# A change to a kernel

A Trainium2 kernel in Tile. Each change is traced through the code before it is run; then its result is given, and at the end why.

## The inputs

From the reference program:

~~~python
D_MODEL = 1024
BATCH = 1
SEQ = 256
DEPTH = 2
GRID_W = 64
CTX_LEN = 256
D_CONV = 512
CONV_K = 31
D_SSD = 512
SSD_HEADDIM = 64
SSD_HEADS = D_SSD // SSD_HEADDIM
SSD_GROUPS = 2
SSD_STATE = 128
SSD_CONV_K = 5
SSD_CHUNK = 128
D_BC = SSD_GROUPS * SSD_STATE
D_XBC = D_SSD + 2 * D_BC
D_MIX = D_CONV + D_SSD
D_IN = 2 * D_CONV + D_SSD + D_XBC + 2 * SSD_HEADS
MOE_GROUPS = 4
MOE_PER_GROUP = 4
N_EXPERTS = MOE_GROUPS * MOE_PER_GROUP
MOE_TOPK = 2
EXPERT_FF = 256
RMS_EPS = 1e-6
LN_EPS = 1e-5
DEPTH_2 = 4
CHUNK = 64
N_MIXERS = 3
EPS = 1e-6
N_FOX = (DEPTH_2 + 2) // 3
N_S5 = (DEPTH_2 + 1) // 3
N_POOL = DEPTH_2 // 3
FOX_HEADS = 16
FOX_HEAD_DIM = D_MODEL // FOX_HEADS
Q_BLOCK = 128
FOX_IN = 3 * D_MODEL + FOX_HEADS
FORGET_BIAS_CENTER = 3.0
S5_GROUP = 16
S5_GROUPS = D_MODEL // S5_GROUP
S5_STATE = 64
S5_DT_MIN = 1e-3
S5_DT_MAX = 1e-1
POOL_WINDOWS = (2, 4, 8, 16)
POOL_GROUPS = len(POOL_WINDOWS)
POOL_WIDTH = D_MODEL // POOL_GROUPS
F32 = jnp.float32
def setup_inputs(seed=0):
    out = dict(first_inputs(seed))
    for name, value in second_inputs(seed + 1).items():
        if name != "x":
            out[name + "_2"] = value
    return out
def setup_inputs(seed=0):
    import zlib
    import numpy as np
    out = dict(_drawn_inputs(seed))
    spreads = {}
    factors = {'g_mix': 3.019,
     'conv_ln_g': 5.606,
     'conv_ln_b': 5.427,
     'ssd_conv_b': 7.797,
     'd_skip': 64.0,
     'ssd_norm_g': 8.363,
     'b_router_group': 39.857,
     'b_router_expert': 27.828,
     's5_a_re_2': 64.0,
     's5_b_re_2': 2.92,
     's5_b_im_2': 2.849,
     's5_c_re_2': 2.9,
     's5_c_im_2': 2.858,
     'pool_b_2': 8.0,
     'g_ffn': 4.906,
     'conv_b': 2.727}
    for name, (base, spread) in spreads.items():
        noise = np.random.default_rng([zlib.crc32(name.encode()), seed]).standard_normal(out[name].shape)
        drawn = base * np.exp(spread * noise) if base else spread * noise
        out[name] = jnp.asarray(drawn.astype(out[name].dtype))
    for name, factor in factors.items():
        out[name] = (out[name] * factor).astype(out[name].dtype)
    return out
~~~

## The kernel

This version passes the check below. Parts that the changes do not touch are left out, as marked.

~~~python
from contextlib import ExitStack
import concourse.bass as bass
import concourse.tile as tile
from concourse import mybir
from concourse._compat import with_exitstack
F32 = mybir.dt.float32
F32R = mybir.dt.float32r
I32 = mybir.dt.int32
BF16 = mybir.dt.bfloat16
AF = mybir.ActivationFunctionType
ALU = mybir.AluOpType
AX = mybir.AxisListType
PSUM = bass.MemoryType.PSUM
P = 128
D = 1024
KC = D // P
# ... lines 17 to 20 left out
class Net:
# ... lines 22 to 26 left out
    def mm(self, out, a, b, start, stop):
        self.nc.tensor.matmul(out, a, b, start=start, stop=stop, skip_group_check=True)
    def mm3(self, out, wh, wl, xh, xl, start, stop):
        self.mm(out, wh, xh, start, False)
        self.mm(out, wh, xl, False, False)
        self.mm(out, wl, xh, False, stop)
    def split(self, hi, lo, src, lo_eng=None):
        self.nc.scalar.activation(hi, src, AF.Copy)
        (lo_eng or self.nc.vector).tensor_tensor(lo, src, hi.bitcast(F32), op=ALU.subtract)
    def wpool(self, c, raw, w):
        self.wp = c.enter_context(self.tc.tile_pool(name="weights", bufs=1))
        self.wbufs = raw, w
    def raw(self, src, a, n):
        r = self.wp.tile([P, a, n], F32, name="raw", tag="raw", bufs=self.wbufs[0])
        self.nc.sync.dma_start(r, src)
        return r
    def piece(self, src, shape, lo_eng=None, pool=None, n=2):
        p, n = (pool, n) if pool else (self.wp, self.wbufs[1])
        wh = p.tile([P] + shape, F32R, name="wh", tag="wh", bufs=n)
        wl = p.tile([P] + shape, F32R, name="wl", tag="wl", bufs=n)
        self.split(wh, wl, src, lo_eng)
        return wh, wl
    def consts(self):
# ... lines 50 to 58 left out
        cp = self.c1p
# ... lines 60 to 88 left out
    def columns(self, name, parts, q):
        nc = self.nc
        n = sum(r for _, r in parts)
        t = self.tmp.tile([n, P], F32, name="colraw", tag="colraw", bufs=2)
        at = 0
        for ap, r in parts:
            q.dma_start(t[at:at + r], ap)
            at += r
        ps = self.pm.tile([P, n], F32, name="colps", tag="mm")
        nc.tensor.transpose(ps, t, self.ident[:n, :n])
        o = self.c1p.tile([P, n], F32, name=name)
        nc.vector.tensor_copy(o, ps)
        return o
    def rstd(self, r, ps, n, eps=0):
        self.nc.scalar.activation(r, ps, AF.Sqrt, bias=self.eps[:, eps:eps + 1], scale=1.0 / n)
        self.nc.vector.reciprocal(r, r)
    def block1(self):
        nc, tc, i = self.nc, self.tc, self.i
        with ExitStack() as c1:
            self.wpool(c1, 5, 3)
            self.c1p = c1.enter_context(tc.tile_pool(name="consts1", bufs=1))
            self.consts()
            self.big = c1.enter_context(tc.tile_pool(name="big", bufs=1))
            self.hs = [self.x, self.big.tile([P, KC, T], F32, name="hc")]
# ... lines 113 to 118 stand in the diff
                    self.tmp = c2.enter_context(tc.tile_pool(name="tmp", bufs=1))
                    self.pm = c2.enter_context(tc.tile_pool(name="pm", bufs=8, space=PSUM))
                    self.mmtag, self.t2b = "mm", 5
                    if l == 0:
# ... lines 123 to 125 left out
    def load_x(self):
        nc, i = self.nc, self.i
        c16 = self.tmp.tile([16, P], F32, name="c16")
        nc.scalar.dma_start(c16[0:8], i["c"].rearrange("a (k p) -> (a k) p", p=P))
        nc.scalar.dma_start(c16[8:16], i["c_ctx"].rearrange("(k p) -> k p", p=P))
        ps = self.pm.tile([P, 16], F32, name="c16p", tag="mm")
        nc.tensor.transpose(ps, c16, self.ident[:16, :16])
# ... lines 133 to 147 stand in the diff
            for s in range(2):
                for j in range(2):
                    nc.tensor.transpose(ps[:, 2 * s + j], xr[s][:, j, k * P:(k + 1) * P], self.ident)
# ... lines 151 to 160 stand in the diff
        m = lambda n: i[n][l].rearrange("k (c p) -> (k c) p", p=P)
        p1 = self.columns(f"pv{l}", [(v("b_ada"), 48), (v("g_mix"), 8), (v("g_ffn"), 8), (v("conv_b"), 4),
                                     (v("conv_ln_g"), 4), (v("conv_ln_b"), 4), (v("ssd_conv_b"), 8),
                                     (v("ssd_norm_g"), 4)], q)
# ... lines 165 to 169 left out
        cp = self.c1p
        dsk = cp.tile([P, 4], F32, name=f"dsk{l}")
        for e in range(2):
            q.dma_start(dsk[64 * e:64 * e + 64],
                        i["d_skip"][l].rearrange("(a c e) -> a e c", e=2, a=1)[:, e].broadcast_to([64, 4]))
        dtb = cp.tile([P, 16], F32, name=f"dtb{l}")
        q.dma_start(dtb, i["dt_bias"][l].rearrange("(a d) h -> a (d h)", a=1).broadcast_to([P, 16]))
        al = cp.tile([P, 16], F32, name=f"al{l}")
        q.dma_start(al, i["a_log"][l].rearrange("(a d) h -> a (d h)", a=1).broadcast_to([P, 16]))
        r.update(dsk=dsk, dtb=dtb, a=al)
        self.PV[l] = r
# ... lines 181 to 223 stand in the diff
    def vec(self, l, v, k, s):
        return self.AD[l][:, 8 * v + k, s:s + 1]
    def ssq_begin(self, streams):
        self.ssq, self.ssn = self.pm.tile([P, streams * T], F32, name="ssq", tag="mm"), streams
    def ssq_add(self, k):
        n = self.ssn * T
        sq = self.tmp.tile([P, n], F32, name="sq", tag="t2", bufs=self.t2b)
        for s in range(self.ssn):
            self.nc.scalar.activation(sq[:, s * T:s * T + T], self.hs[s][:, k], AF.Square)
        self.mm(self.ssq, self.ones, sq, k == 0, k == KC - 1)
    def ssq_end(self):
        r = self.rs1 = self.rsn[0][:, :2 * T] if self.ssn == 2 else self.rsn[1]
        self.nc.scalar.activation(r, self.ssq, AF.Sqrt, bias=self.eps[:, 0:1], scale=1.0 / D)
        self.nc.vector.reciprocal(r, r)
    def modulated(self, l, which, streams, out_f=None, each=None):
# ... lines 239 to 241 left out
        xh = self.b16("xh")
        xl = self.b16("xl")
        for k in range(KC):
            t = self.tmp.tile([P, n], F32, name="nrm", tag="t2", bufs=self.t2b)
# ... lines 246 to 252 stand in the diff
            if each:
                each(k, xh, xl)
        return xh, xl
    def b16(self, name, dt=F32R, shape=None):
        return self.big.tile(shape or [P, KC, 2 * T], dt, name=name, tag="b16", bufs=5)
    def mixer(self, l):
        nc, i = self.nc, self.i
        last = l == 1
        NS = 1 if last else 2
        NX = T * NS
        win = i["w_in"][l].rearrange("(k p) n -> p k n", p=P)
        wdr = self.raw(win[:, :, 2560:2576], KC, 16)
        wd = self.wp.tile([P, KC, 32], F32R, name="wd32", tag="wh", bufs=self.wbufs[1])
        self.split(wd[:, :, 0:16], wd[:, :, 16:32], wdr)
        rug = [self.raw(win[:, :, at:at + 256], KC, 256) for at in (0, 512)]
        w0 = [self.piece(r[:, :, 0:P], [KC, P]) for r in rug]
        p0 = [self.pm.tile([P, NX], F32, name="proj", tag="mm") for _ in range(2)]
        pt = self.pm.tile([32, 4 * P], F32, name="tmw", tag="mm")
        def first(k, xh, xl):
            self.mm(pt, wd[:, k], xh[:, k], k == 0, False)
            self.mm(pt, wd[:, k], xl[:, k], False, k == KC - 1)
# ... lines 274 to 277 left out
        pd = self.turned(pt, 16, 4, self.pm, self.tmp, "mm")
# ... lines 279 to 282 left out
        nc.scalar.activation(a, pv["a"], AF.Exp)
        nc.vector.tensor_scalar(a, a, -1.0, None, op0=ALU.mult)
        nc.vector.tensor_tensor(dt, pd[:, :, 0:16], bc(pv["dtb"]), op=ALU.add)
# ... lines 286 to 294 stand in the diff
        convs = []
        def conv(n):
            while n and convs:
                if next(convs[0], self) is self:
                    convs.pop(0)
                else:
# ... lines 301 to 308 stand in the diff
                rug = [self.raw(win[:, :, at:at + 256], KC, 256) for at in (256, 768)]
            pu, pg = p0 if c == 0 else [proj(*self.piece(r[:, :, b * P:b * P + P], [KC, P]), NX) for r in rug]
            convs.append(self.conv31(l, c, self.gated(c, pu, pg, NS), cz, NS))
            step(4)
        rows = self.decays(dta, NS)
        xbc = self.b16("xbc", F32)
        xdt = self.b16("xdt", F32)
        for a in range(4):
            r = self.raw(win[:, :, 1536 + 256 * a:1792 + 256 * a], KC, 256)
            for b in range(2):
                c = 2 * a + b
                ns = 1 if last and c >= 6 else 2
                ps = proj(*self.piece(r[:, :, b * P:b * P + P], [KC, P]), ns * T)
                self.conv5(l, c, ps, xbc, ns)
                step(5)
        for a in range(2):
            r = self.raw(win[:, :, 1024 + 256 * a:1280 + 256 * a], KC, 256)
            for b in range(2):
                ps = proj(*self.piece(r[:, :, b * P:b * P + P], [KC, P]), NX)
# ... lines 328 to 331 left out
        if not last:
            self.params(1, nc.gpsimd)
        ssq = self.pm.tile([P, NX], F32, name="ssq", tag="mm")
        self.ssd(l, xbc, xdt, cz, dt, dta, rows, NS, ssq, conv, self.conv_norm(l, cz, NX))
        mh = self.b16("mh")
        ml = self.b16("ml")
        r = self.tmp.tile([P, NX], F32, name="rstd", tag="rstd", bufs=1)
# ... lines 339 to 344 stand in the diff
            if k0 == 0:
                if m % 2 == 0:
                    ws["raw"] = self.raw(wo[:, :, P * m:P * m + 256], KC, 256)
                ws[m] = self.piece(ws["raw"][:, :, m % 2 * P:m % 2 * P + P], [KC, P])
# ... lines 349 to 354 stand in the diff
            nc.vector.scalar_tensor_tensor(xbc[:, k, :NX], xbc[:, k, :NX], pv["snorm"][:, k:k + 1], r, op0=ALU.mult, op1=ALU.mult)
            self.split(mh[:, 4 + k, :NX], ml[:, 4 + k, :NX], xbc[:, k, :NX])
        self.ssq_begin(NS)
        for m in range(KC):
            wout(m, 4 if m < 3 else 0, KC)
            for s in range(NS):
                sl = slice(s * T, s * T + T)
                o = self.hs[s][:, m]
                nc.vector.scalar_tensor_tensor(o, ps[m][:, sl], self.vec(l, 2, m, s), o, op0=ALU.mult, op1=ALU.add)
# ... lines 364 to 367 left out
    def turned(self, ps, n, TC, pm, tmp, tag):
        nc = self.nc
        o = tmp.tile([2 * n, TC * P], F32, name="tmo", tag="t2", bufs=self.t2b)
        nc.scalar.copy(o, ps)
        pt = pm.tile([P, TC, 2 * n], F32, name="tmt", tag=tag)
        for j in range(TC):
            nc.tensor.transpose(pt[:, j], o[:, j * P:j * P + P], self.ident[:2 * n, :2 * n])
# ... lines 375 to 381 stand in the diff
        nc.vector.tensor_scalar(u, e, 1.0, None, op0=ALU.add)
        nc.scalar.activation(g, u, AF.Ln)
        nc.vector.tensor_scalar(m, u, 1.0, None, op0=ALU.is_equal)
# ... lines 385 to 390 left out
    def gated(self, c, pu, pg, NS):
        nc = self.nc
        sg = self.tmp.tile([P, NS * T], F32, name="sg", tag="t2", bufs=self.t2b)
# ... lines 394 to 410 left out
    def conv31(self, l, c, v, cz, NS):
# ... lines 412 to 417 left out
        if c < 2:
            v4 = vp.rearrange("p (r w) -> p r w", r=4)
            o = x.rearrange("p (r w) -> p r w", r=4)
            for k in range(31):
                ops[0].append((o, v4[:, :, k:k + 64], k))
        else:
            for d in (0, -3, -2, -1, 1, 2, 3):
                a, b = max(0, -64 * d), min(T, T - 64 * d)
                ops[0].append((x[:, a:b], vp[:, a + 64 * d:b + 64 * d], 15 + d))
        if NS == 2:
            for k in range(31):
                ops[1].append((cz[:, c, T:2 * T], vc[:, k:k + T], k))
        for n in range(31):
            for o in ops:
                if n < len(o):
                    dst, src, k = o[n]
                    if n == 0:
                        nc.vector.tensor_scalar(dst, src, w(k), bias, op0=ALU.mult, op1=ALU.add)
                    else:
                        nc.vector.scalar_tensor_tensor(dst, src, w(k), dst, op0=ALU.mult, op1=ALU.add)
            yield
    def conv5(self, l, c, ps, xbc, ns):
        nc, pv = self.nc, self.PV[l]
        xr = self.tmp.tile([P, ns, T + 4], F32, name="xr", tag="t2", bufs=self.t2b)
        nc.gpsimd.memset(xr[:, :, 0:2], 0.0)
        nc.gpsimd.memset(xr[:, :, T + 2:T + 4], 0.0)
        nc.scalar.activation(xr[:, :, 2:T + 2], ps.rearrange("p (s t) -> p s t", s=ns), AF.Copy)
        y = self.tmp.tile([P, ns, T], F32, name="c5", tag="t2", bufs=self.t2b)
        w = lambda k: pv["sconv_w"][:, k, c:c + 1]
        nc.vector.tensor_scalar(y, xr[:, :, 0:T], w(0), pv["sconv_b"][:, c:c + 1], op0=ALU.mult, op1=ALU.add)
        for k in range(1, 5):
            nc.vector.scalar_tensor_tensor(y, xr[:, :, k:k + T], w(k), y, op0=ALU.mult, op1=ALU.add)
        nc.scalar.activation(xbc[:, c, :ns * T], y, AF.Silu)
    def conv_norm(self, l, cz, NX):
        nc, pv = self.nc, self.PV[l]
        t = lambda n: self.tmp.tile([P, NX], F32, name=n, tag="t2", bufs=self.t2b)
        pm = self.pm.tile([P, NX], F32, name="mu", tag="mm")
# ... lines 455 to 457 left out
        nc.scalar.activation(mu, pm, AF.Copy, scale=1.0 / 512)
# ... lines 459 to 461 left out
        ps = self.pm.tile([P, NX], F32, name="ssq", tag="mm")
# ... lines 463 to 470 left out
        self.rstd(r, ps, 512, eps=1)
# ... lines 472 to 477 left out
    def decays(self, dta, NS):
        nc, tmp, pm = self.nc, self.tmp, self.pm
        def parts(t, src):
            nc.gpsimd.memset(t.bitcast(F32), 0.0)
            nc.scalar.activation(t[0:16], src, AF.Copy)
            nc.vector.tensor_tensor(t[32:48], src, t[0:16].bitcast(F32), op=ALU.subtract)
        rows = []
        for s in range(NS):
# ... lines 486 to 488 left out
            rows.append(tmp.tile([P, 2, 2, P], F32R, name="rt", tag="rt", bufs=2))
            parts(rows[s], pr)
# ... lines 491 to 495 left out
        ef = tmp.tile([16, 2, T], F32, name="ef", tag="t2", bufs=self.t2b)
# ... lines 497 to 504 left out
        for q in range(2):
            nc.scalar.activation(cols[:, q], pc[:, q], AF.Copy, scale=1.0 if q else -1.0)
        return rows, erow, cols
    def scaled(self, j, xbc, xdt, dt):
        nc = self.nc
        hd = lambda t: t.rearrange("p (h d) -> p h d", d=64)
        pt = self.pm.tile([P, 512], F32, name="ptx", tag="mm")
        for c in range(4):
            nc.tensor.transpose(pt[:, c * P:c * P + P], xbc[:, c, j * P:j * P + P], self.ident)
        for d in range(2):
            nc.vector.tensor_tensor(hd(xdt[:, 2 * j + d]), hd(pt), dt[:, j, 8 * d:8 * d + 8, None].to_broadcast([P, 8, 64]), op=ALU.mult)
    def ssd(self, l, xbc, xdt, cz, dt, dta, rows, NS, ssq, conv, cnorm):
        nc, pv, tmp, pm = self.nc, self.PV[l], self.tmp, self.pm
        RT, erow, cols = rows
        hd = lambda t: t.rearrange("p (h d) -> p h d", d=64)
        xd = lambda j, d: xdt[:, 2 * j + d]
        st = self.b16("st", F32)
# ... lines 522 to 524 left out
        es = self.b16("es", F32, [P, 4, 6, P])
        def states():
# ... lines 527 to 537 left out
            for j in (2, 3):
                pt = pm.tile([P, 512], F32, name="ptx", tag="mm")
                js = slice(j * P, j * P + P)
                for c in range(4):
                    nc.tensor.transpose(pt[:, c * P:c * P + P], xbc[:, c, js], self.ident)
                for d in range(2):
                    nc.vector.tensor_tensor(hd(xw[:, j - 2, d]), hd(pt), wst[:, j - 2, 8 * d:8 * d + 8, None].to_broadcast([P, 8, 64]), op=ALU.mult)
# ... lines 545 to 547 left out
                nc.scalar.activation(bt[:, j - 2], pb, AF.Copy)
                yield
            for d in range(2):
                ph = pm.tile([P, 512], F32, name="ph", tag="mm")
                for g in range(2):
                    gs = slice(g * T, g * T + T)
                    for j in range(2):
                        self.mm(ph[:, gs], bt[:, j, g], xw[:, j, d, gs], j == 0 and g == 0, j == 1)
                nc.scalar.activation(h0[:, d], ph, AF.Copy)
                yield
        def finish(s, c):
            sl = slice(s * T, s * T + T)
            y = xbc[:, c, sl]
            nc.gpsimd.tensor_tensor(y, y, cz[:, 4 + c, sl], op=ALU.mult)
            sq = tmp.tile([P, T], F32, name="sq", tag="t2", bufs=self.t2b)
            nc.scalar.activation(sq, y, AF.Square)
            return lambda: self.mm(ssq[:, sl], self.ones, sq, c == 0 and s == NS - 1, c == 3)
        def carry(c):
            y, cT = xbc[:, c, 0:T], xbc[:, 6 + c // 2, 0:T]
            pz = pm.tile([P, 2, T], F32, name="pz", tag="mm")
            eA = tmp.tile([P, 2, T], F32, name="eA", tag="t2", bufs=self.t2b)
            for e in range(2):
# ... lines 570 to 573 left out
                hs = slice(64 * e, 64 * e + 64)
                nc.scalar.activation(eA[hs], pA[hs], AF.Copy)
# ... lines 576 to 581 left out
        def head(n, s, c, e):
# ... lines 583 to 603 left out
                pys[s, c] = pm.tile([P, T], F32, name="py", tag="mm")
# ... lines 605 to 611 left out
            if e:
                y = xbc[:, c, s * T:s * T + T]
                nc.vector.scalar_tensor_tensor(y, y, pv["dsk"][:, c:c + 1], py, op0=ALU.mult, op1=ALU.add)
                later.append((s, c))
        live, n, before = [], 0, states()
        todo = [(s, c, e) for s in reversed(range(NS)) for c in range(4) for e in range(2)]
        half = len(todo) // 2
        sums = []
        while todo or live or later:
            if todo:
                live.insert(0, head(n, *todo.pop(0)))
            live = [g for g in live if next(g, self) is not self]
            while sums:
                sums.pop(0)()
            if next(before, self) is self and later:
                s, c = later.pop(0)
                if s == 0:
                    carry(c)
                sums.append(finish(s, c))
            if n < half:
                conv(8)
            elif n == half:
# ... lines 634 to 640 stand in the diff
            f()
        for _ in cnorm:
            pass
    def moe(self, l, cap):
        nc, tc, i = self.nc, self.tc, self.i
        NS = 2 if l == 0 else 1
        NT, TC = NS * T, 2 * NS
        FAR = 1 << 20
        with ExitStack() as c2:
            self.t2b = 3
            tmp = self.tmp = c2.enter_context(tc.tile_pool(name="etmp", bufs=1))
            dr = c2.enter_context(tc.tile_pool(name="edram", bufs=1, space=bass.MemoryType.DRAM))
            td = dr.tile([NT, D], F32, name="td")
            yd = dr.tile([2 * NT, D], F32, name="yd")
# ... lines 655 to 657 left out
            self.mmtag = "py"
            wg = [i[n][l].rearrange("e (k p) f -> e p k f", p=P) for n in ("w_gate", "w_up")]
            wdn = i["w_down"][l].rearrange("e (f p) n -> e p f n", p=P)
            xh, xl, pos, sel, comb, kk = self.route(l, NS, NT, TC, td, tmp, pe)
            slots = self.slots(cap, TC, pos, sel, comb, kk, tmp, pe, FAR)
            xy = self.b16("xy", F32, [P, 4, D])
            nc.gpsimd.memset(xy[:, 0:2], 0.0)
            next(slots)
            gt = self.b16("gt", F32R, [P, 2, 2, KC, P])
            idx = {}
            def gather(e):
                gidx, _, _ = self.slot[e // 4]
# ... lines 670 to 673 left out
            for e in range(N_EXP):
                gather(e)
                if e == 0:
                    over = self.overflow(cap, TC, pos, sel, comb, kk, tmp, pe, od, wd, FAR)
                if e % 4 == 1:
                    next(slots, None)
                gh, gl = self.gathered(xy[:, e % 2], gt[:, e % 2], cap, pe)
                _, sidx, wcol = self.slot[e // 4]
                q = slice(e % 4, e % 4 + 1)
# ... lines 683 to 689 stand in the diff
                    wc = tmp.tile([P, TC], F32, name="wc")
                    for dst, src in ((oc, od), (wc, wd)):
                        nc.sync.dma_start(dst, src[:, bass.ds(e, 1)].rearrange("(j p) a -> p (j a)", p=P), allow_slow_non_contiguous=True)
                    one = lambda a: a[bass.ds(e, 1)].rearrange("a p k f -> p (a k) f")
                    for j in range(TC):
                        js = slice(j * P, j * P + P)
                        self.expert(lambda k: xh[:, k, js], lambda k: xl[:, k, js], P, one(wg[0]), one(wg[1]), one(wdn),
                                    wc[:, j:j + 1], oc[:, j:j + 1], yd, NT, tmp, pe, xy[:, 2 + j % 2])
            self.combine(l, NS, TC, yd, tmp, pe)
    def gathered(self, t, o, cap, pe):
        nc = self.nc
        gh, gl = o[:, 0], o[:, 1]
        for b in range(2):
# ... lines 703 to 706 left out
            s = slice(4 * b, 4 * b + 4)
            self.split(gh[:, s, :cap], gl[:, s, :cap], px[:, :, :cap])
        return [gh[:, :, :cap], gl[:, :, :cap]]
    def expert(self, xh, xl, n, wg, wu, wd, wcol, sidx, yd, NT, tmp, pe, y):
        nc = self.nc
        r = [self.raw(wg, KC, 256), self.raw(wu, KC, 256)]
        rd = self.raw(wd, 2, D)
        gu = pe.tile([P, 2, 256], F32, name="gu", bufs=2)
        for b in range(2):
            for q in range(2):
                wh, wl = self.piece(r[q][:, 4 * b:4 * b + 4], [4, 256])
                for kk in range(4):
                    k = 4 * b + kk
                    self.mm(gu[:n, q], xh(k), wh[:, kk], k == 0 and q == 0, False)
                    self.mm(gu[:n, q], xh(k), wl[:, kk], False, False)
                    self.mm(gu[:n, q], xl(k), wh[:, kk], False, k == KC - 1)
# ... lines 723 to 730 left out
        self.split(hh[:, :, :n], hl[:, :, :n], ph[:, :, :n])
        py = pe.tile([P, 2, 512], F32, name="py", bufs=1)
        for f in range(2):
            wh, wl = self.piece(rd[:, f], [D])
            for q in range(2):
                qs = slice(512 * q, 512 * q + 512)
                self.mm(py[:n, q], hh[:, f, :n], wh[:, qs], f == 0, False)
                self.mm(py[:n, q], hh[:, f, :n], wl[:, qs], False, False)
                self.mm(py[:n, q], hl[:, f, :n], wh[:, qs], False, f == 1)
        nc.scalar.activation(y[:n], py[:n].rearrange("p a b -> p (a b)"), AF.Copy, scale=wcol[:n])
        nc.gpsimd.indirect_dma_start(out=yd, out_offset=bass.IndirectOffsetOnAxis(ap=sidx[:n], axis=0), in_=y[:n], in_offset=None,
                                     bounds_check=2 * NT - 1, oob_is_err=False)
    def first_max(self, v, n, tmp, shape):
        nc = self.nc
        m = tmp.tile([P] + shape[:-1], F32, name=n + "m")
        o = tmp.tile([P] + shape, F32, name=n + "o")
        o1 = tmp.tile([P] + shape[:-1], F32, name=n + "1")
        b = lambda t: t[:, :, None].to_broadcast([P] + shape)
        nc.vector.tensor_reduce(m, v, axis=AX.X, op=ALU.max)
        nc.vector.tensor_tensor(o, v, b(m), op=ALU.is_equal)
        nc.vector.tensor_tensor(o, o, self.desc[:, None, :].to_broadcast([P] + shape), op=ALU.mult)
# ... lines 752 to 771 stand in the diff
        def each(k, xh, xl):
            pt = pr.tile([P, TC, P], F32, name="xt", tag="px", bufs=2)
            for j in range(TC):
                nc.tensor.transpose(pt[:, j], f[:, k, j * P:j * P + P], self.ident)
# ... lines 776 to 787 stand in the diff
        t1 = lambda n: tmp.tile([P, TC], F32, name=n)
        t4 = lambda n: tmp.tile([P, TC, 4], F32, name=n)
        t16 = lambda n: tmp.tile([P, TC, 16], F32, name=n)
# ... lines 791 to 800 left out
        _, gp = softmax(g, gm, "g")
# ... lines 802 to 821 left out
        sel, kk, comb = t16("sel"), t16("kk"), t16("comb")
# ... lines 823 to 827 left out
        for dst, src in ((sel, s4), (kk, o2), (comb, w4)):
            nc.vector.tensor_tensor(q16(dst), src[:, :, None, :].to_broadcast([P, TC, 4, 4]), o44, op=ALU.mult)
# ... lines 830 to 833 left out
            for jj in range(j):
                self.mm(pp[:, j], self.onesb, selb[:, jj], jj == 0, False)
            self.mm(pp[:, j], self.LTb, selb[:, j], j == 0, True)
# ... lines 837 to 843 stand in the diff
        G = N_EXP // 4
        c = tmp.tile([P, TC, N_EXP, 7], BF16, name="rc")
        ip = tmp.tile([P, 1], I32, name="ip")
# ... lines 847 to 851 left out
        nc.vector.tensor_copy(c[:, :, :, 3], kk)
# ... lines 853 to 858 left out
        pm = tmp.tile([P, TC, N_EXP], F32, name="pm1")
        nc.vector.scalar_tensor_tensor(pm, pos, 1.0, sel, op0=ALU.add, op1=ALU.mult)
        nc.vector.tensor_scalar(pm, pm, 1.0, None, op0=ALU.subtract)
        sl = tmp.tile([P, P], I32, name="sli")
        nc.gpsimd.iota(sl, pattern=[[1, P]], base=0, channel_multiplier=0)
        slf = tmp.tile([P, P], F32, name="slf")
        nc.gpsimd.tensor_copy(slf, sl)
        self.slot = []
        for g in range(4):
            gs = slice(G * g, G * g + G)
# ... lines 869 to 888 left out
            self.slot.append((gidx, sidx, wcol))
            yield
    def overflow(self, cap, TC, pos, sel, comb, kk, tmp, pr, od, wd, FAR):
# ... lines 892 to 904 left out
        nc.vector.tensor_tensor(r, kk, row[:, :, None].to_broadcast([P, TC, N_EXP]), op=ALU.add)
# ... lines 906 to 912 left out
    def combine(self, l, NS, TC, yd, tmp, pe):
        nc = self.nc
        y = yd.rearrange("(j p k) d -> j p k d", p=P, k=2)
        yt = self.b16("yt", F32, [P, 2, 2, D])
        self.ssq, self.ssn = pe.tile([P, NS * T], F32, name="ssq", tag="gu", bufs=2), NS
        for j in range(TC):
            t = yt[:, j % 2]
            nc.sync.dma_start(t, y[j])
            ts = slice(j % 2 * P, j % 2 * P + P)
            for b in range(2):
                bs = slice(512 * b, 512 * b + 512)
                (nc.gpsimd if b else nc.vector).tensor_tensor(t[:, 0, bs], t[:, 0, bs], t[:, 1, bs], op=ALU.add)
            for b in range(2):
# ... lines 926 to 929 left out
                h = self.hs[j // 2]
# ... lines 931 to 934 left out
                sq = tmp.tile([P, 4, P], F32, name="sq", tag="t2", bufs=self.t2b)
# ... lines 936 to 939 left out
    def block2(self):
        nc, tc, i = self.nc, self.tc, self.i
        with ExitStack() as c1:
# ... lines 943 to 945 left out
            self.pm = c1.enter_context(tc.tile_pool(name="pm2", bufs=1, space=PSUM))
# ... lines 947 to 949 left out
            with tc.tile_pool(name="s5p", bufs=1) as self.sp:
                steps = self.s5_setup()
                self.fox(0, self.V["ffn"][0], lambda: [next(steps, None) for _ in range(2)])
                for _ in steps:
                    pass
            with tc.tile_pool(name="s5c", bufs=1) as sp:
                with tc.tile_pool(name="s5u", bufs=1) as su:
                    self.s5_table(sp, su)
                    self.ffn(0, self.V["mix"][1])
                with tc.tile_pool(name="s5t", bufs=1) as st:
                    self.s5(st, self.V["ffn"][1])
            with tc.tile_pool(name="cnt", bufs=1) as ct:
# ... lines 962 to 968 left out
    def bank(self, shape, dt=F32):
        return self.pm.tile(shape, dt, name="mm", tag="mm", bufs=8)
    def acc(self):
        b = [self.bank([P, 2, T]) for _ in range(KC // 2)]
# ... lines 973 to 975 left out
    def columns2(self, parts, pool):
        nc = self.nc
        n = sum(r for _, r in parts)
        t = self.tmp.tile([n, P], F32, name="colraw", tag="colraw", bufs=1)
        at = 0
        for ap, r in parts:
            nc.gpsimd.dma_start(t[at:at + r], ap)
            at += r
        ps = self.bank([P, n])
# ... lines 985 to 988 left out
    def setup2(self):
        nc, i = self.nc, self.i
        v = lambda n: i[n].rearrange("... (k p) -> (... k) p", p=P) if len(i[n].shape) == 1 else i[n].rearrange("l (k p) -> (l k) p", p=P)
# ... lines 992 to 1006 left out
    def rstd2(self, ps):
        r = self.tmp.tile([P, T], F32, name="rstd", tag="rstd", bufs=2)
        self.nc.scalar.activation(r, ps, AF.Sqrt, bias=self.eps[:, 0:1], scale=1.0 / D)
# ... lines 1010 to 1016 left out
    def prep(self, k):
        nc = self.nc
        x = self.x[:, k]
        if self.g is not None:
            s = self.g[:, k:k + 1]
            nc.scalar.activation(self.gh[:, k], x, AF.Copy, scale=s)
            nc.vector.scalar_tensor_tensor(self.gl[:, k], x, s, self.gh[:, k].bitcast(F32), op0=ALU.mult, op1=ALU.subtract)
        self.square(self.ssq, x, k)
# ... lines 1025 to 1031 left out
    def residual(self, src, g, last=False):
# ... lines 1033 to 1037 left out
    def ffn(self, l, gnext):
# ... lines 1039 to 1044 left out
        with self.tc.tile_pool(name="ffn", bufs=1) as fp:
            self.ffn_body(fp, w, wd, FF, acc, gh, gl, rs)
        self.residual(lambda m: acc[m], gnext)
    def ffn_body(self, fp, w, wd, FF, acc, gh, gl, rs):
        nc = self.nc
        down = None
        for c in range(FF // 256):
            r = [self.raw(w[:, :, q * FF + 256 * c:q * FF + 256 * c + 256], KC, 256) for q in range(2)]
            rd = self.raw(wd[:, 2 * c:2 * c + 2], 2, D)
            for s in range(2):
                f = 2 * c + s
                gu = self.bank([P, 2, T])
                for q in range(2):
                    wh, wl = self.piece(r[q][:, :, s * P:s * P + P], [KC, P])
# ... lines 1059 to 1076 left out
    def linear(self, w, src_h, src_l, emit):
        n = w.shape[2]
        kc = w.shape[1]
        for a in range(n // 256):
            r = self.raw(w[:, :, 256 * a:256 * a + 256], kc, 256)
            for b in range(2):
                wh, wl = self.piece(r[:, :, b * P:b * P + P], [kc, P])
# ... lines 1084 to 1087 left out
    def fox(self, j, gnext, aside=None):
        aside = aside or (lambda: None)
        with self.tc.tile_pool(name="fox", bufs=1) as fp:
            oh, ol = self.fox_body(j, fp, aside)
        self.linear_residual(self.i["fox_w_out_2"][j].rearrange("(k p) n -> p k n", p=P), oh, ol, gnext)
    def fox_body(self, j, fp, aside):
# ... lines 1094 to 1112 left out
        for q, at in ((0, 0), (1, 0), (2, P)):
# ... lines 1114 to 1121 left out
        for b in range(4):
            r = self.raw(w[:, :, 2 * D + 256 * b:2 * D + 256 * b + 256], KC, 256)
            pv = self.bank([P, 2, 256])
            for h in range(2):
                wh, wl = self.piece(r[:, 4 * h:4 * h + 4], [4, 256])
# ... lines 1127 to 1138 left out
        for a in range(4):
            rq = self.raw(w[:, :, 256 * a:256 * a + 256], KC, 256)
            rk = self.raw(w[:, :, D + 256 * a:D + 256 * a + 256], KC, 256)
            for b in range(2):
                qk = t("qk", [P, 2, T])
                for q, (raw, sc) in enumerate(((rq, 0.125), (rk, 1.0))):
                    wh, wl = self.piece(raw[:, :, b * P:b * P + P], [KC, P])
# ... lines 1146 to 1155 left out
        for _ in pend:
# ... lines 1157 to 1165 left out
    def heads(self, c, qk, v, c48, oh, ol, t):
        nc = self.nc
        ps = []
# ... lines 1169 to 1190 left out
        for e in range(2):
# ... lines 1192 to 1194 left out
            pt = t("pt", [P, 3, P], 3)
# ... lines 1196 to 1218 left out
    def pool_layer(self, g, gnext):
        with self.tc.tile_pool(name="pool", bufs=1) as fp:
            self.pool_body(g, gnext, fp)
    def pool_body(self, g, gnext, fp):
# ... lines 1223 to 1225 left out
        wp = i["pool_w_2"][0]
        self_rs = self.rs
        self.prep_begin(gnext)
        for gi in range(4):
            ic = self.ic[:, gi]
            r = self.raw(wp[gi].rearrange("(k p) n -> p k n", p=P), 2, 256)
            wh, wl = self.piece(r, [2, 256])
# ... lines 1233 to 1259 left out
    def s5_setup(self):
        nc, i = self.nc, self.i
        v = nc.vector
        NS = 32
        sp = self.sp
        arena, at = sp.tile([P, 4096], F32, name="s5a"), [0]
# ... lines 1266 to 1296 left out
        ang, lo, kk = big(), big(), big()
# ... lines 1298 to 1347 left out
        for q, n in enumerate(("s5_c_re_2", "s5_c_im_2")):
            pad = pads[q]
            nc.gpsimd.memset(pad, 0.0)
            src = i[n][0].rearrange("(m q e) c p -> q e c m p", q=4, e=2)
# ... lines 1352 to 1371 left out
    def s5_table(self, sp, su):
        nc = self.nc
        NS = 32
# ... lines 1375 to 1413 left out
    def s5(self, st, gnext):
# ... lines 1415 to 1422 left out
        def state(m, a):
# ... lines 1424 to 1429 left out
            A, B, Z = t("A", [P, 2, T], 3), t("B", [P, 2, T], 3), t("Z", [P, 2, T], 2)
# ... lines 1431 to 1439 left out
            A, B = t("A", [P, 2, T], 3), t("B", [P, 2, T], 3)
# ... lines 1441 to 1451 left out
        def turn(*new):
            live[:] = [g for g in [*new, *live] if next(g, self) is not self]
        raw = None
        for m in range(KC + 1):
            if m < KC:
                if m % 2 == 0:
                    raw = self.raw(w[:, :, P * m:P * m + 256], KC, 256)
                wh, wl = self.piece(raw[:, :, m % 2 * P:m % 2 * P + P], [KC, P])
# ... lines 1460 to 1476 left out
        for a in range(4):
            rv = [self.raw(wg[:, :, q * D + 256 * a:q * D + 256 * a + 256], KC, 256) for q in range(2)]
            for b in range(2):
                m = 2 * a + b
                ps = []
                for q in range(2):
                    wh, wl = self.piece(rv[q][:, :, b * P:b * P + P], [KC, P])
# ... lines 1484 to 1525 left out
~~~

## The check

Each version is built for the chip and then run in the instruction-level simulator with its race detector on. The run must end, and the outputs must be finite and agree with the reference within bounds. A version can fail by a data race, a semaphore race, a deadlock, NaN or inf, wrong values, a read of memory that it has not written, or a refusal by the build. The simulator fills memory that was never written with NaN and refuses most reads of bytes that still belong to an earlier tile. Tile gives a tile its slot at its first write; tiles of one tag take their slots in the order in which the code first writes them, while other ready work may be reordered; a deadlock over slots is found when the kernel is built.

## Change 1, to the kernel above

~~~diff
--- before.py
+++ after.py
@@ -113,6 +113,9 @@
             self.AD = [self.c1p.tile([P, 48, 2], F32, name=f"AD{l}") for l in range(2)]
             self.A = [self.c1p.tile([P, 2, KC, 2], F32, name=f"A{l}") for l in range(2)]
             self.PV = [None, None]
+            self.adar = self.c1p.tile([P, 4, P], F32, name="adar")
+            nc.gpsimd.memset(self.adar, 0.0)
+            self.turns = []
             self.adag = [self.ada(0), self.ada(1)]
             for l in range(2):
                 with ExitStack() as c2:
@@ -133,15 +136,18 @@
         sc = self.tmp.tile([P, 16], F32, name="silc")
         nc.scalar.activation(sc, ps, AF.Silu)
         self.sc4 = self.c1p.tile([P, KC, 4], F32R, name="sc4")
+        self.sc2 = self.c1p.tile([P, KC, 2], F32, name="sc2")
         src = sc.rearrange("p (s k) -> p k s", s=2)
         nc.vector.tensor_copy(self.sc4[:, :, 0:2], src)
         nc.vector.tensor_tensor(self.sc4[:, :, 2:4], src, self.sc4[:, :, 0:2].bitcast(F32), op=ALU.subtract)
-        self.fill(1)
+        nc.vector.tensor_copy(self.sc2, src)
+        self.fill(3)
         xr = []
         for s, name in enumerate(("x", "ctx")):
-            xr.append(self.raw(i[name].rearrange("a (j p) d -> p (a j) d", p=P), 2, D))
+            xr.append(self.b16("xr", F32, [P, 2, D]))
+            nc.sync.dma_start(xr[s], i[name].rearrange("a (j p) d -> p (a j) d", p=P))
         self.params(0, nc.scalar)
-        self.fill(1)
+        self.fill(3)
         self.ssq_begin(2)
         for k in range(KC):
             ps = self.pm.tile([P, 4, P], F32, name="xps", tag="mm")
@@ -151,10 +157,10 @@
             for s in range(2):
                 (nc.scalar.copy if s else nc.vector.tensor_copy)(self.hs[s][:, k], ps[:, 2 * s:2 * s + 2].rearrange("p j t -> p (j t)"))
             self.ssq_add(k)
-            if k % 4 == 3:
-                self.fill(1)
+            self.fill(1)
         self.ssq_end()
-        self.fill(4)
+        self.fill(2)
+        self.ada_flush()
     def params(self, l, q):
         i = self.i
         v = lambda n: i[n][l].rearrange("(k p) -> k p", p=P)
@@ -181,43 +187,56 @@
     def ada(self, l):
         nc, i = self.nc, self.i
         w = i["w_ada"][l].rearrange("(k p) n -> p k n", p=P)
-        AD, A = self.AD[l], self.A[l]
-        for b in range(3):
-            rows = self.c1p.tile([P, 4, P], F32, name="adar", tag="adar", bufs=1)
-            nc.gpsimd.memset(rows, 0.0)
-            for a in range(4):
-                g = 4 * b + a
-                ps = self.pm.tile([4, 512], F32, name="adaps", tag=self.mmtag)
-                for half in range(2):
-                    r = self.raw(w[:, 4 * half:4 * half + 4, 512 * g:512 * g + 512], 4, 512)
-                    for q in range(2):
-                        wh, wl = self.piece(r[:, 2 * q:2 * q + 2], [2, 512], None if l == 0 and b == 0 else nc.gpsimd)
-                        for kk in range(2):
-                            k = 4 * half + 2 * q + kk
-                            self.mm(ps, self.sc4[:, k], wh[:, kk], k == 0, False)
-                            self.mm(ps, self.sc4[:, k], wl[:, kk], False, k == 7)
-                    if half == 0:
-                        yield
-                nc.scalar.activation(rows[32 * a:32 * a + 4], ps.rearrange("p (j n) -> p j n", j=4), AF.Copy)
-                if a < 3:
-                    yield
+        AD, A, rows = self.AD[l], self.A[l], self.adar
+        raw = [None]
+        def prep(u):
+            g, half, q = u // 4, u // 2 % 2, u % 2
+            if q == 0:
+                raw[0] = self.raw(w[:, 4 * half:4 * half + 4, 512 * g:512 * g + 512], 4, 512)
+            r = raw[0][:, 2 * q:2 * q + 2]
+            return r if l else self.piece(r, [2, 512], nc.gpsimd if u >= 16 else None)
+        def turn(b):
             pv = self.PV[l]
             pt = self.pm.tile([P, 4, P], F32, name="adat", tag=self.mmtag)
             for j in range(4):
                 nc.tensor.transpose(pt[:, j], rows[:, j], self.ident)
             pt = pt.rearrange("p j (a r) -> p a j r", r=32)
-            sl = slice(16 * b, 16 * b + 16)
-            o = AD[:, sl].rearrange("p (a j) s -> p a j s", j=4)
+            o = AD[:, 16 * b:16 * b + 16].rearrange("p (a j) s -> p a j s", j=4)
             for a in range(4):
                 nc.vector.tensor_tensor(o[:, a], pt[:, a, :, 0:2], pv["b_ada"][:, 16 * b + 4 * a:16 * b + 4 * a + 4, None].to_broadcast([P, 4, 2]), op=ALU.add)
-            nc.vector.tensor_tensor(o, o, pt[:, :, :, 2:4], op=ALU.add)
+            if l == 0:
+                nc.vector.tensor_tensor(o, o, pt[:, :, :, 2:4], op=ALU.add)
             if b != 1:
                 n, at, gn = (0, 8, "g_mix") if b == 0 else (1, 32, "g_ffn")
                 nc.vector.scalar_tensor_tensor(A[:, n], AD[:, at:at + 8], 1.0, pv[gn][:, :, None].to_broadcast([P, 8, 2]),
                                                op0=ALU.add, op1=ALU.mult)
+        ready = ps = None
+        for u in range(48):
+            cur = ready or prep(u)
+            ready = None if self.hold or u == 47 else prep(u + 1)
+            self.ada_flush()
+            if u % 4 == 0:
+                ps = self.pm.tile([4, 512], F32, name="adaps", tag=self.mmtag)
+            for kk in range(2):
+                k = 2 * (u % 4) + kk
+                if l:
+                    self.mm(ps[0:2], self.sc2[:, k], cur[:, kk], k == 0, k == 7)
+                else:
+                    self.mm(ps, self.sc4[:, k], cur[0][:, kk], k == 0, False)
+                    self.mm(ps, self.sc4[:, k], cur[1][:, kk], False, k == 7)
+            if u % 4 == 3:
+                a, n = u // 4 % 4, 2 if l else 4
+                nc.scalar.activation(rows[32 * a:32 * a + n], ps[0:n].rearrange("p (j n) -> p j n", j=4), AF.Copy)
+            if u % 16 == 15:
+                self.turns.append((turn, u // 16))
             yield
-    def fill(self, n):
-        for _ in range(n):
+    def ada_flush(self):
+        while self.turns:
+            f, b = self.turns.pop(0)
+            f(b)
+    def fill(self, n, hold=False):
+        for m in range(n):
+            self.hold = hold and m == n - 1
             for g in self.adag:
                 if next(g, self) is not self:
                     break
@@ -246,7 +265,7 @@
             f = self.tmp.tile([P, n], F32, name="nrmf", tag="t2", bufs=self.t2b) if out_f is None else out_f[:, k, :n]
             for s in range(streams):
                 sl = slice(s * T, s * T + T)
-                (nc.gpsimd if s else nc.vector).tensor_tensor(t[:, sl], self.hs[s][:, k], r[:, sl], op=ALU.mult)
+                (nc.gpsimd if s and not which else nc.vector).tensor_tensor(t[:, sl], self.hs[s][:, k], r[:, sl], op=ALU.mult)
                 nc.scalar.activation(f[:, sl], t[:, sl], AF.Identity, bias=self.vec(l, 3 * which, k, s),
                                      scale=self.A[l][:, which, k, s:s + 1])
             self.split(xh[:, k, :n], xl[:, k, :n], f)
@@ -286,9 +305,12 @@
         nc.vector.tensor_tensor(dt, dt, pd[:, :, 16:32], op=ALU.add)
         self.softplus(dt, dt, [4, 16])
         nc.vector.tensor_tensor(dta, dt, bc(a), op=ALU.mult)
+        l0 = [True] + 35 * [False]
         def proj(wh, wl, n):
             ps = self.pm.tile([P, n], F32, name="proj", tag="mm")
             for k in range(KC):
+                if k in (2, 6) and not last:
+                    self.fill(1, l0.pop())
                 self.mm3(ps, wh[:, k], wl[:, k], xh[:, k, :n], xl[:, k, :n], k == 0, k == KC - 1)
             return ps
         cz = self.b16("cz", F32)
@@ -301,8 +323,6 @@
                     n -= 1
         def step(n):
             conv(n)
-            if not last:
-                self.fill(1)
         for c in range(4):
             b = c % 2
             if c == 2:
@@ -339,6 +359,7 @@
         self.rstd(r, ssq, 512)
         for k in range(4):
             self.split(mh[:, k, :NX], ml[:, k, :NX], cz[:, k, :NX], nc.gpsimd)
+        self.router_weights(l)
         wo = i["w_out"][l].rearrange("(k p) n -> p k n", p=P)
         ws, ps = {}, {}
         def wout(m, k0, k1):
@@ -349,6 +370,9 @@
                 ps[m] = self.pm.tile([P, NX], F32, name="wout", tag="mm")
             for k in range(k0, k1):
                 self.mm3(ps[m], ws[m][0][:, k], ws[m][1][:, k], mh[:, k, :NX], ml[:, k, :NX], k == 0, k == KC - 1)
+        if last:
+            self.fill(48)
+            self.ada_flush()
         for m in range(3):
             wout(m, 0, 4)
         for k in range(4):
@@ -375,7 +399,7 @@
         return pt
     def softplus(self, out, x, shape, pool=None):
         nc = self.nc
-        t = lambda n: (pool or self.tmp).tile([x.shape[0]] + shape, F32, name=n, tag=n, bufs=1)
+        t = lambda n: (pool or self.tmp).tile([x.shape[0]] + shape, F32, name=n, tag=n if pool else "t2", bufs=1 if pool else self.t2b)
         e, u, g, m = t("sp_e"), t("sp_u"), t("sp_g"), t("sp_m")
         nc.scalar.activation(e, x, AF.Abs)
         nc.scalar.activation(e, e, AF.Exp, scale=-1.0)
@@ -634,7 +658,7 @@
                 conv(1000)
             else:
                 next(cnorm, None)
-            if l == 0 and n % 2 and n < 16:
+            if l == 1:
                 self.fill(1)
             n += 1
         for f in sums:
@@ -683,7 +707,7 @@
                 self.expert(lambda k: gh[:, k], lambda k: gl[:, k], cap, wg[0][e], wg[1][e], wdn[e], wcol[:, q],
                             sidx[:, q], yd, NT, tmp, pe, xy[:, 2 + e % 2])
             if l == 0:
-                self.fill(8)
+                self.fill(12, True)
             with tc.If(over > 0):
                 with tc.For_i(0, N_EXP, 1) as e:
                     oc = tmp.tile([P, TC], I32, name="oc")
@@ -752,20 +776,23 @@
         nc.vector.tensor_reduce(o1, o, axis=AX.X, op=ALU.max)
         nc.vector.tensor_tensor(o, o, b(o1), op=ALU.is_equal)
         return m, o
+    def router_weights(self, l):
+        nc, i = self.nc, self.i
+        wr = self.wp.tile([P, KC, 20], F32, name="wr", tag="raw", bufs=self.wbufs[0])
+        br = self.c1p.tile([P, 20], F32, name="br", tag="br", bufs=1)
+        for n, at in (("group", slice(0, 4)), ("expert", slice(4, 20))):
+            nc.sync.dma_start(wr[:, :, at], i[f"w_router_{n}"][l].rearrange("(k p) n -> p k n", p=P))
+            nc.sync.dma_start(br[:, at], i[f"b_router_{n}"][l].rearrange("(a n) -> a n", a=1).broadcast_to([P, at.stop - at.start]))
+        wrs = self.c1p.tile([P, KC, 40], F32R, name="wrs", tag="wrs", bufs=1)
+        self.split(wrs[:, :, 0:20], wrs[:, :, 20:40], wr)
+        self.router = wrs, br
     def route(self, l, NS, NT, TC, td, tmp, pr):
         nc, i = self.nc, self.i
         if l == 0:
             self.desc = self.c1p.tile([P, 4], F32, name="desc")
             for q in range(4):
                 nc.vector.memset(self.desc[:, q:q + 1], float(4 - q))
-        wr = tmp.tile([P, KC, 20], F32, name="wr")
-        nc.gpsimd.dma_start(wr[:, :, 0:4], i["w_router_group"][l].rearrange("(k p) n -> p k n", p=P))
-        nc.gpsimd.dma_start(wr[:, :, 4:20], i["w_router_expert"][l].rearrange("(k p) n -> p k n", p=P))
-        br = tmp.tile([P, 20], F32, name="br")
-        nc.gpsimd.dma_start(br[:, 0:4], i["b_router_group"][l].rearrange("(a n) -> a n", a=1).broadcast_to([P, 4]))
-        nc.gpsimd.dma_start(br[:, 4:20], i["b_router_expert"][l].rearrange("(a n) -> a n", a=1).broadcast_to([P, 16]))
-        wrs = tmp.tile([P, KC, 40], F32R, name="wrs")
-        self.split(wrs[:, :, 0:20], wrs[:, :, 20:40], wr)
+        wrs, br = self.router
         f = self.b16("mf", F32)
         tt = self.b16("tt", F32).rearrange("p k t -> p (k t)")[:, :TC * D].rearrange("p (j d) -> p j d", j=TC)
         pl = pr.tile([40, TC * P], F32, name="tmw", tag="gu", bufs=2)
@@ -776,12 +803,16 @@
             (nc.vector.tensor_copy if k % 2 else nc.scalar.copy)(tt[:, :, k * P:k * P + P], pt)
             self.mm(pl, wrs[:, k], xh[:, k, :NT], k == 0, False)
             self.mm(pl, wrs[:, k], xl[:, k, :NT], False, k == KC - 1)
+            if l == 0:
+                self.fill(1)
+        if l == 0:
+            self.fill(2)
         xh, xl = self.modulated(l, 1, NS, f, each)
         for j in range(TC):
             nc.scalar.dma_start(td[j * P:j * P + P], tt[:, j])
         pl = self.turned(pl, 20, TC, pr, tmp, "ph")
         if l == 0:
-            self.fill(4)
+            self.fill(6)
         lg = tmp.tile([P, TC, 20], F32, name="lg")
         nc.vector.tensor_tensor(lg, pl[:, :, 0:20], br[:, None, :].to_broadcast([P, TC, 20]), op=ALU.add)
         nc.vector.tensor_tensor(lg, lg, pl[:, :, 20:40], op=ALU.add)
@@ -837,7 +868,7 @@
         pos = t16("pos")
         nc.vector.tensor_copy(pos, pp)
         if l == 0:
-            self.fill(4)
+            self.fill(4, True)
         return xh, xl, pos, sel, comb, kk
     def slots(self, cap, TC, pos, sel, comb, kk, tmp, pr, FAR):
         nc = self.nc
~~~

### Trace

1. The hunks in order.
- `block1`: one persistent `adar` [P,4,P] in `consts1`, zeroed once, and a list `turns`.
- `load_x`: `sc2` F32 copy; `xr` moves from tag `raw` to tag `b16`; fills become 3+3+8+2, then `ada_flush`.
- `ada`: 48 steps per layer. `prep(u+1)` runs one step ahead. Layer 1 multiplies raw F32 weights by `sc2`. `turn` is deferred through `turns`.
- `fill`: gains `hold`.
- `modulated`: the engine for s=1 depends on `which`.
- `proj`: fills at k=2 and 6 when not `last`; `step` no longer fills.
- `mixer`: `router_weights(l)`, and `fill(48)` plus flush when `last`.
- `softplus`: scratch moves to tag `t2`.
- `ssd`: fills when l == 1.
- `moe` and `route`: fills 2, 8, 6, 4 and 12; the router tiles come from `self.router`.

2. Step counts. `load_x` makes 3+3+8+2 = 16 fills, so ada 0 runs u=0..15. At u=15, `u % 16 == 15` queues turn 0, and the explicit `ada_flush` runs it after `params(0, nc.scalar)` has set `PV[0]`. It fills AD columns 0..15 and A[:,0], which is what the first `modulated` reads. In mixer 0, `proj` runs 6 times (c=1..3), 8 times for xBC and 4 times for z: 18 calls and 36 fills. The list `[True] + 35 * [False]` holds 36 entries and `pop()` takes from its end, so only the 36th fill is held. Fills 1 to 32 run u=16..47; fills 33 to 36 run ada 1 u=0..3. Turn 2 of ada 0 is flushed at ada 1 u=0, before the layer 0 MoE.

3. Layer 1 counts. In `route`, `fill(2)` stands before `modulated` and runs u=4,5; the eight fills in `each` run u=6..13; `fill(6)` runs u=14..19; `fill(4, True)` runs u=20..23. After the experts, `fill(12, True)` runs u=24..35. Turn 0 is flushed at u=16, after `params(1, nc.gpsimd)` in mixer 0. Turn 1 is flushed at u=32. The remaining 12 steps run in the layer 1 `ssd` or in `fill(48)`; turn 2 runs in the following `ada_flush`. Each AD column is written before its reader. A fill on exhausted generators does nothing.

4. Can an open `adaps` block the expert's `py`, declared with `bufs=1` under the same tag? Groups are four steps long. At the expert loop 24 steps are done, at the `tc.If` 36, and at the end of mixer 0 four. All are multiples of 4, so the bank has already been copied by `nc.scalar.activation(rows[...])`. While groups 4..7, 8..11 and 12..15 are open in `route`, the printed users are tags `px`, `gu` and `ph`. At u=16 `adat` needs the slot that `adaps` of 12..15 held; its only later reader is the copy to `rows`, so it frees. The tag of `pp` is not printed, but at that point 20 steps are done and no group is open.

5. Rows. For l=0 four rows per group are written at 32a; for l=1 two, `ps[0:2]`, so rows 32a+2 and +3 keep layer 0 values. `turn` adds `2:4` only under `if l == 0`. Every other row is the memset zero. The next write to `rows` after a queued turn is three steps past the flush. Start partitions 0, 32, 64 and 96 are aligned. An F32 matmul is of the same kind as the one with `sq`, which is declared F32; `sc2` is written in full by `tensor_copy(self.sc2, src)` before the first fill.

6. Tag `wh`, 3 slots. Inside `proj`: the projection's piece, `cur`, and the piece of `prep(u+1)`, written before `cur` is read. That is exactly 3. The next projection piece comes after two of them have been read. Before `wout`, which holds three pieces (m=0..2), the last fill belongs to ada 1, which takes no `wh`, and it is held.

7. Does the start of mixer 0 exceed the count? The final `fill(2)` in `load_x` is not held, so `ready = prep(16)` keeps one `wh`. Then come `wd` (tag `wh`) and two `w0` pieces: four tiles for three slots. The second `w0` must wait for a release. `ready` is read only in a later `proj`, behind `p0` in tag `mm`, so it cannot supply the slot. `wd`, however, is read after its own split only by the two `pt` matmuls in `first`, for k=0..7, and these need only `xh` and `xl`. `pt` is first written before any use of `w0` in the printed lines of `first`, so its bank does not wait on `p0`. Tile may let this ready work go ahead of the blocked split and the blocked `p0` matmuls. After k=7 `wd` is released, and the second `w0` gets its slot. Tag `wl` has `ready` and two `w0`: 3. It is a stall rather than a cycle, provided the scheduler passes the blocked work; lines 274 to 277 are not printed.

8. Tag `raw`, 5 slots. At that same start: one ada raw (pieces 16 and 17), `wdr` and two `rug`, so 4. In `proj`: two `rug` plus at most two ada raws. Later: `wr` plus at most two ada raws. The held fills stop at u=3, 23 and 35, each the last quarter pair of a raw, so none stays alive through the experts.

9. `b16`: two `xr` of 8 KiB in slots of 16 KiB, each filled by its DMA, read by the transposes, then released before the mixer needs more than three.

10. `softplus` takes four `t2` tiles of 5 in the mixer; `tmo` ends with its transposes. A call that passes a pool keeps its old tags. Block 2's calls are not printed.

11. PSUM in the layer 1 `ssd`: one extra bank for `adaps`, with tag `mm` at 8. Previously the layer 0 loop also kept an open `adaps` between fills at odd n, alongside `conv_norm` and `carry`. The last turn waits until after the loop. The full live set of `head` is left out.

12. Router tiles: `wrs` and `br` have `bufs=1`, and layer 1 overwrites them only after layer 0's reads, which Tile tracks. Both slices of `wr` and `br` (0:4, 4:20) are written by DMAs before the split. The sync DMAs neither cast nor touch PSUM.

13. Space: `consts1` grows by 64 + 1280 + 96 = 1440 bytes (the 80 of `br` padded to 96); the `sp_*` tags free 4×256 = 1024 in the mixer, and `etmp` loses the router tiles. The growth is small.

14. Weighing: no data order is broken, since Tile orders every shared tile, and the AD timing holds by count. The riskiest new access is the fourth `wh` tile at the start of mixer 0, closed by the independent release of `wd` through `pt`. If that reordering does not happen, the failure would be a deadlock at build. The forecast is a pass.

Verdict before the run: it passes the check (chance of passing: 71 in 100).

### Result

The version passed the check.

## Why change 1 passed

A near version read memory that it had not written, or went out of bounds:

~~~text
RuntimeError: Attempt to read data for sbuf tensor A1_110 (id: 26) accessed memory that's uninitialized
~~~

From that version to this one:

~~~diff
--- before.py
+++ after.py
@@ -371,4 +371,7 @@
             for k in range(k0, k1):
                 self.mm3(ps[m], ws[m][0][:, k], ws[m][1][:, k], mh[:, k, :NX], ml[:, k, :NX], k == 0, k == KC - 1)
+        if last:
+            self.fill(48)
+            self.ada_flush()
         for m in range(3):
             wout(m, 0, 4)
@@ -657,5 +660,5 @@
                 next(cnorm, None)
             if l == 1:
-                self.fill(1, n == 11)
+                self.fill(1)
             n += 1
         for f in sums:
~~~

The easiest place to break is the last deferred `turn` of layer 1. In `ada`, u=47 only appends to `self.turns`. The pending call runs when a later step reaches `self.ada_flush()` inside `for u in range(48)`, or when the flush is called directly. Turn 2 of layer 0 is picked up by layer 1's u=0. Layer 1 has no later step: the next `fill` just ends the generator, so no number of fills runs its turn 2.

That turn writes AD columns 32 to 47 and, through `n, at, gn = ... (1, 32, "g_ffn")`, `A[:, 1]`. The second layer's MoE reads it in `modulated` as `self.A[l][:, which, k, s:s + 1]` with `which` 1.

Under `if last:`, `self.fill(48)` finishes whatever the `ssd` loop left, and `self.ada_flush()` runs turn 2 before `wout` and that MoE.

The near version lacked both lines and had `self.fill(1, n == 11)`. Even if all 12 remaining steps had run in the loop, turn 2 would have stayed queued. Its message, an uninitialized read of `A1_110`, names the tile `A1`, likely its unwritten `[:, 1]` half. The hold flag changes nothing at u=47, which never prepares a successor.

The rule that a queued turn runs only at a flush comes from the code; the message confirms the missing write.

On a chip. No chip run of this version is shown, and a pass in the simulator leaves that open.

The trace in hindsight. The forecast was right. Step 3 decided it: "turn 2 runs in the following `ada_flush`", with 36 steps done before the layer 1 `ssd` and 12 left. Recounted, its 2, 8, 6, 4 and 12 fills after u=0..3 give u=4..35. 

Step 14 ranked the fourth `wh` tile as riskiest; the near run shows that turn 2 of layer 1 was the point that actually broke.

Step 7 rested on reordering by the scheduler and on left-out lines of `first`; the pass settles that no slot deadlock arises there. Step 11 left the live set of `head` open; the pass settles that the build finds room for it. Step 4's tag of `pp` and step 10's block 2 calls are likewise settled for this build and simulator run.

To carry over. When a change queues a generator's final work for a later step to run, check who runs the entry queued by the very last step. An exhausted generator runs nothing, so where no other generator's step flushes the queue first, an explicit flush must precede the first reader.
